# A change to a kernel

A Trainium2 kernel in raw Bass. Each change is traced through the code before it is run; then its result is given, and at the end why.

## The inputs

From the reference program:

~~~python
D_MODEL = 1024
BATCH = 1
SEQ = 512
DEPTH = 1
DEC_BATCH = 1
DEC_SEQ = 1024
PAST_LEN = 128
D_RWKV = 512
RWKV_HEAD = 64
RWKV_HEADS = D_RWKV // RWKV_HEAD
W_LORA = 32
A_LORA = 32
G_LORA = 96
GN_EPS = 64e-5
C_CONV = 512
CONV_W = 31
LN_EPS = 1e-5
N_BRANCHES = 2
N_EXPERTS = 16
D_FF_EXPERT = 1024
CAPACITY_FACTOR = 2
RMS_EPS = 1e-6
RWKV_COLS = 3 * D_RWKV + 2 * W_LORA + 2 * A_LORA + G_LORA
IN_COLS = RWKV_COLS + 2 * C_CONV + N_BRANCHES * D_MODEL
kernel_name = "hybrid_rwkv7_conformer_ec_moe_encoder"
_drawn_inputs = setup_inputs
def setup_inputs(seed: int = 0) -> dict:
    key = jax.random.key(seed)
    ks = jax.random.split(key, 32)
    L, D, E, F = DEPTH, D_MODEL, N_EXPERTS, D_FF_EXPERT
    f32 = jnp.float32
    nrm = lambda k, shape, s: jax.random.normal(k, shape, f32) * s
    return {
        "x_prompt": nrm(ks[0], (BATCH, SEQ, D), 1.0),
        "x_sample": nrm(ks[1], (DEC_BATCH, DEC_SEQ, D), 1.0),
        "norm_mix": 1.0 + nrm(ks[2], (L, D), 0.05),
        "w_in": nrm(ks[3], (L, D, IN_COLS), D ** -0.5),
        "shift_mu_prev": jax.random.uniform(ks[4], (L, RWKV_COLS), f32, 0.0, 0.5),
        "shift_mu_next": jax.random.uniform(ks[5], (L, RWKV_COLS), f32, 0.0, 0.5),
        "decay_w0": jax.random.uniform(ks[6], (L, 2, D_RWKV), f32, -5.0, -1.0),
        "decay_up": nrm(ks[7], (L, 2, W_LORA, D_RWKV), 0.1),
        "iclr_a0": nrm(ks[8], (L, 2, D_RWKV), 0.1),
        "iclr_up": nrm(ks[9], (L, 2, A_LORA, D_RWKV), 0.1),
        "gate_up": nrm(ks[10], (L, G_LORA, D_RWKV), G_LORA ** -0.5),
        "k_k": 0.85 + nrm(ks[11], (L, D_RWKV), 0.05),
        "k_a": 1.0 + nrm(ks[12], (L, D_RWKV), 0.05),
        "r_k": nrm(ks[13], (L, RWKV_HEADS, RWKV_HEAD), 0.1),
        "lnx_w": 1.0 + nrm(ks[14], (L, D_RWKV), 0.05),
        "lnx_b": nrm(ks[15], (L, D_RWKV), 0.02),
        "w_o_rwkv": nrm(ks[16], (L, D_RWKV, D), D_RWKV ** -0.5),
        "dw_kernel": nrm(ks[17], (L, CONV_W, C_CONV), CONV_W ** -0.5),
        "dw_bias": nrm(ks[18], (L, C_CONV), 0.02),
        "conv_ln_w": 1.0 + nrm(ks[19], (L, C_CONV), 0.05),
        "conv_ln_b": nrm(ks[20], (L, C_CONV), 0.02),
        "w_o_conv": nrm(ks[21], (L, C_CONV, D), C_CONV ** -0.5),
        "w_out": nrm(ks[22], (L, D, D), D ** -0.5),
        "norm_ffn": 1.0 + nrm(ks[23], (L, D), 0.05),
        "router_w": nrm(ks[24], (L, D, E), D ** -0.5),
        "router_b": nrm(ks[25], (L, E), 0.01),
        "exp_w_gate": nrm(ks[26], (L, E, D, F), D ** -0.5),
        "exp_w_up": nrm(ks[27], (L, E, D, F), D ** -0.5),
        "exp_w_down": nrm(ks[28], (L, E, F, D), F ** -0.5),
        "norm_final": 1.0 + nrm(ks[29], (D,), 0.05),
    }
def setup_inputs(seed=0):
    import zlib
    import numpy as np
    out = dict(_drawn_inputs(seed))
    spreads = {}
    factors = {'decay_up': 4.592,
     'iclr_a0': 3.725,
     'k_k': 3.644,
     'k_a': 2.898,
     'lnx_w': 3.434,
     'lnx_b': 7.835,
     'dw_bias': 4.051,
     'conv_ln_b': 5.72,
     'router_b': 25.484,
     'conv_ln_w': 3.485,
     'norm_ffn': 2.703}
    for name, (base, spread) in spreads.items():
        noise = np.random.default_rng([zlib.crc32(name.encode()), seed]).standard_normal(out[name].shape)
        drawn = base * np.exp(spread * noise) if base else spread * noise
        out[name] = __import__('jax').numpy.asarray(drawn.astype(out[name].dtype))
    for name, factor in factors.items():
        out[name] = (out[name] * factor).astype(out[name].dtype)
    return out
~~~

## The kernel

This version passes the check below. Parts that the changes do not touch are left out, as marked.

~~~python
import numpy as np
import concourse.bass as bass
from concourse import mybir
from contextlib import ExitStack
F32 = mybir.dt.float32
U32 = mybir.dt.uint32
F32R = mybir.dt.float32r
ALU = mybir.AluOpType
ACT = mybir.ActivationFunctionType
AXIS = mybir.AxisListType
P = 128
D = 1024
KD = D // P
T_PROMPT, T_SAMPLE = 512, 1024
T = T_PROMPT + T_SAMPLE
BLK = 512
NB = T // BLK
DR = 512
HEADS, HD = 8, 64
HP = DR // P
# ... lines 21 to 23 left out
CC = 512
CT = CC // P
# ... lines 26 to 30 left out
CH = 64
# ... lines 32 to 68 left out
    put("eps", np.tile(np.array([[RMS_EPS, GN_EPS, LN_EPS, 0.0]]), (P, 1)))
    t = np.arange(HD)
    for d in range(2):
        after = t[:, None] > t[None, :] if d == 0 else t[:, None] < t[None, :]
# ... lines 73 to 89 left out
class Chain:
    def __init__(self, eng, sem):
        self.eng, self.sem, self.base, self.n = eng, sem, 0, 0
# ... lines 93 to 97 left out
    def link(self, ins):
        self.count(ins)
        self.wait()
# ... lines 101 to 113 left out
def allocate(nc, ctx, g):
    g.sb = lambda name, shape, dt=F32: ctx.enter_context(nc.sbuf_tensor(name, shape, dt))
    g.banks = ctx.enter_context(nc.psum_tensor("bank", [P, 8 * BLK], F32))
    g.bank = [g.banks[:, i * BLK:(i + 1) * BLK] for i in range(8)]
# ... lines 118 to 127 left out
    g.conv_dram = nc.dram_tensor("conv_dram", (P, CT, T), F32).ap()
# ... lines 129 to 180 left out
def project(nc, a, g):
    with ExitStack() as ctx:
        sb = lambda name, shape, dt=F32: ctx.enter_context(nc.sbuf_tensor(name, shape, dt))
        sem = nc.alloc_semaphore
# ... lines 185 to 215 left out
        squared, halved, summed, logged, rooted, normed = (
            sem(f"p_{n}") for n in ("squared", "halved", "summed", "logged", "rooted", "normed"))
# ... lines 218 to 234 left out
        bank = lambda t, b: g.bank[3 * (t % 2) + b]
# ... lines 236 to 238 left out
        tok = lambda b: slice(b * BLK, (b + 1) * BLK)
# ... lines 240 to 267 left out
        with nc.Block() as block:
# ... lines 269 to 360 left out
                            mm = nc.tensor.matmul(g.bank[6 + b % 2][:], g.c("ones"), square[b][h][:, k, :],
                                                  start=(h == 0 and k == 0), stop=(h == 1 and k == many - 1))
# ... lines 363 to 503 left out
            def _(act):
                def high(t):
                    act.wait_ge(w_in, 16 * (t + 1))
                    if t >= 2:
                        act.wait_ge(projected, t - 1)
                    nc.scalar.activation(w_high[t % 2][:], w[:], ACT.Copy).then_inc(w_high_done, 1)
# ... lines 510 to 514 left out
                def root(b):
                    act.wait_ge(summed, 2 * b + 2)
                    act.wait_ge(normed, KD * b)
                    nc.scalar.activation(inv, g.bank[6 + b % 2][:], ACT.Ln, bias=g.c("eps", 0, 1),
                                         scale=1.0 / D).then_inc(logged, 1)
# ... lines 520 to 582 left out
                def rates(p):
                    hp, b, d = piece(p)
                    for n, (out, free) in enumerate(((f0, l_a), (f1, v_b))):
# ... lines 586 to 589 left out
                        nc.scalar.activation(out, unit_bank(number["rate", p, n])[:], ACT.Sigmoid,
                                             bias=g.v(("decay_w0", "iclr_a0")[n], HP * d + hp)).then_inc(a_rate, 1)
# ... lines 592 to 603 left out
                def bonus(q):
                    hp, b = divmod(q, NB)
                    act.wait_ge(m_bonus, q + 1)
                    nc.scalar.activation(g.bonus[:, 4 * b:4 * b + 4, 2 * hp:2 * hp + 2],
                                         unit_bank(number["bonus", q, 0])[:, 0:8].rearrange("p (n h) -> p n h", h=2),
                                         ACT.Copy).then_inc(a_bonus, 1)
                def stage(unit):
# ... lines 611 to 618 left out
                    nc.scalar.activation(TM[m % 2], unit_bank(number[unit])[:].rearrange("p (n c) -> p n c", n=4),
                                         ACT.Copy).then_inc(a_stage, 1)
                def key_squares(hp):
# ... lines 622 to 625 left out
                    for b in range(NB):
                        nc.scalar.activation((f0, f1, f2)[b], nkk[:, tok(b)], ACT.Square).then_inc(a_square, 1)
                def key_norms(hp):
                    for b in range(NB):
                        f = (f0, f1, f2)[b]
                        act.wait_ge(v_max, NB * hp + b + 1)
                        nc.scalar.activation(f, f, ACT.Ln).then_inc(a_norm, 1)
                    for b in range(NB):
                        f = (f0, f1, f2)[b]
                        act.wait_ge(a_norm, 2 * NB * hp + b + 1)
                        nc.scalar.activation(f, f, ACT.Exp, scale=-0.5).then_inc(a_norm, 1)
# ... lines 637 to 669 left out
            def _(dve):
                ch = Chain(dve, dve_step)
                tt, ts, stt = nc.vector.tensor_tensor, nc.vector.tensor_scalar, nc.vector.scalar_tensor_tensor
                def fold(b):
                    for h in range(2):
                        dve.wait_ge(squared, 2 * b + h + 1)
                        v = square[b][h]
                        tt(v[:, 0:2, :], v[:, 0:2, :], v[:, 2:4, :], ALU.add).then_inc(halved, 1)
# ... lines 678 to 682 left out
                def scale(b, ks):
                    for k in ks:
                        stt(x[b][:, k, :], x[b][:, k, :], g.v("norm_mix", k), inv, ALU.mult, ALU.mult).then_inc(normed, 1)
# ... lines 686 to 690 left out
                for b in range(NB):
                    dve.wait_ge(rooted, b + 1)
# ... lines 693 to 751 left out
                def key_normalise(hp):
                    for b in range(NB):
                        dve.wait_ge(a_norm, 2 * NB * hp + NB + b + 1)
                        stt(nkk[:, tok(b)], nkk[:, tok(b)], -1.0, (f0, f1, f2)[b], ALU.mult, ALU.mult).then_inc(v_nkk, 1)
# ... lines 756 to 762 left out
                def factors(p):
# ... lines 764 to 778 left out
                    if d:
                        ch.link(tt(f4, f4, k_first, ALU.add))
                        stt(f4, f4, g.v("r_k", hp), val[:, tok(b)], ALU.mult, ALU.mult).then_inc(v_w, 1)
# ... lines 782 to 807 left out
def scan(nc, a, g):
# ... lines 809 to 813 left out
    with ExitStack() as ctx:
        sb = lambda name, shape, dt=F32: ctx.enter_context(nc.sbuf_tensor(name, shape, dt))
        sem = nc.alloc_semaphore
# ... lines 817 to 831 left out
        XX = many("xx", [P, HP, 2, CH])
# ... lines 833 to 835 left out
        GH = two("gh", [P, HP, 2 * CH])
        FU = two("fu", [P, HEADS, 2, CH])
        YS = many("ys", [P, HEADS * HD])
# ... lines 839 to 844 stand in the diff
        l_g, x_out = [sem(f"s_l_g{s}") for s in range(2)], [sem(f"s_x_out{s}") for s in range(2)]
# ... lines 846 to 850 left out
        bank = g.bank
        banks = g.banks.rearrange("p (k f) -> p k f", f=BLK)
        t_bank = lambda d: bank[d][:, 0:HP * CH].rearrange("p (h c) -> p h c", c=CH)
        x_bank = lambda d: bank[2 + d].rearrange("p (h x c) -> p h x c", x=2, c=CH)
        EARLY, LATE = (4, 5), (6, 7)
# ... lines 856 to 861 stand in the diff
        def chunk_of(d, i):
            return i if d == 0 else NCH - 1 - i
        def inner(d, i):
            at = i % 2 if d == 0 else 1 - i % 2
            return slice(at * CH, (at + 1) * CH)
# ... lines 867 to 875 left out
        with nc.Block() as block:
            @block.sync
            def _(sp):
# ... lines 879 to 931 left out
                def compact(i):
                    m = i // 2
                    sp.wait_ge(x_out[m % 2], 16 * (m // 2 + 1))
                    for d in DIRS:
                        if i >= 2:
                            sp.wait_ge(p_x[d], i - 1)
                        at = ((i % 2) * 2 + d) * HEADS * BLOCKS
# ... lines 939 to 946 stand in the diff
                diagonal(0)
# ... lines 948 to 988 left out
                        values(i + 1)
# ... lines 990 to 995 stand in the diff
                    s = i % 2
# ... lines 997 to 1002 left out
                    else:
                        pe.wait_ge(a_x[d], i * LEVELS + n)
                        x = XX
# ... lines 1006 to 1110 left out
                def body(i):
# ... lines 1112 to 1133 left out
                    if pre:
                        products_c(i + AHEAD)
# ... lines 1136 to 1145 stand in the diff
                    solve(d, NCH - 1)
                for d in DIRS:
# ... lines 1148 to 1151 left out
            def _(act):
                def copy(out, in_):
                    return nc.scalar.activation(out, in_, ACT.Copy)
                def solved(d, i):
# ... lines 1156 to 1158 left out
                    copy(GH[d][:].rearrange("p h c -> p (h c)"), bank[EARLY[d]][:]).then_inc(a_g[d], 1)
# ... lines 1160 to 1168 left out
                def out(d, i):
# ... lines 1170 to 1172 left out
                    copy(YS[d][i % 2][HD:P, :], bank[LATE[d]][HD:P, :]).then_inc(a_y[d], 1)
                def store(d, i):
                    act.wait_ge(a_y[d], i + 1)
                    rows = slice(chunk_of(d, i) * CH, (chunk_of(d, i) + 1) * CH)
                    act.dma_start(g.y_dram[d, rows, :], YS[d][i % 2][HD:P, :]).then_inc(y_out[d][i % 2], 16)
                def receptance(j):
                    for d in DIRS:
                        featured(act, d, j)
                        if j >= RING:
                            act.wait_ge(v_f[d], j - RING + 1)
# ... lines 1183 to 1191 stand in the diff
                    for d in DIRS:
                        level_x(d, i, 0)
# ... lines 1194 to 1207 left out
            def _(pool):
# ... lines 1209 to 1211 left out
                def invert(m):
# ... lines 1213 to 1218 left out
                    for q in range(BASE - 2, 0, -1):
# ... lines 1220 to 1223 left out
                        ch.link(tt(x[:, 0:q, q + 1:BASE], x[:, 0:q, q + 1:BASE], part, ALU.add))
                    nc.gpsimd.tensor_copy(XB[s][:, :, 0, :], x.rearrange("p r c -> p c r")).then_inc(p_c, 1)
                def expand(d, i):
# ... lines 1227 to 1231 left out
                    tt(X0[d][s][:].rearrange("p h x (b c) -> p (h x) b c", c=BASE),
# ... lines 1233 to 1238 stand in the diff
                invert(1)
# ... lines 1240 to 1245 left out
            def _(dve):
# ... lines 1247 to 1286 left out
                def level_n(d, i, n):
                    dve.wait_ge(m_n[d], i * LEVELS + (n + 1))
                    if n >= 1 or i >= 1:
                        dve.wait_ge(m_x[d], i * LEVELS + n)
# ... lines 1291 to 1296 stand in the diff
                    dve.wait_ge(v_c[d], i + 1)
                    dve.wait_ge(l_k[d][i % 2], 16 * (i // 2 + 1))
                    src = banks[:, LATE[0]:LATE[1] + 1, :].rearrange("p r (h x c) -> p h r x c", x=2, c=CH)
                    for x, add in enumerate((PRE[d][i % 2], PY[d][i % RING])):
                        ins = tt(FU[d][:, :, x, :].rearrange("p (h r) c -> p h r c", r=2), src[:, :, :, x, :],
                                 add[:].rearrange("p (h r) c -> p h r c", r=2), ALU.add)
# ... lines 1303 to 1359 left out
MIX_ORDER = (1, 2, 0)
MIX_TILES = 2 * KD
def mixing(nc, a, g):
    QT = BLK // P
    SLOTS = MIX_TILES * NB
    SEG = 2 * E
    with ExitStack() as ctx:
        sb = lambda name, shape, dt=F32: ctx.enter_context(nc.sbuf_tensor(name, shape, dt))
        sem = nc.alloc_semaphore
# ... lines 1369 to 1371 left out
        m_high, m_low = sb("x_m_high", [P, KD, BLK], F32R), sb("x_m_low", [P, KD, BLK], F32R)
        y_high, y_low = sb("x_y_high", [P, HP, BLK], F32R), sb("x_y_low", [P, HP, BLK], F32R)
        c_high, c_low = sb("x_c_high", [P, CT, BLK], F32R), sb("x_c_low", [P, CT, BLK], F32R)
        xt = sb("x_xt", [P, KD, BLK])
# ... lines 1376 to 1382 stand in the diff
        vt = [sb(f"x_vt{j}", [P, DR]) for j in range(QT)]
# ... lines 1384 to 1387 left out
        sg, gup = sb("x_sg", [GLORA, BLK]), sb("x_gup", [GLORA, DR])
# ... lines 1389 to 1391 left out
        lgt = sb("x_lgt", [E, BLK])
# ... lines 1393 to 1404 left out
        sg_in, gup_in, cv_in, ln_in, c_in = (sem(f"x_{n}") for n in ("sg_in", "gup_in", "cv_in", "ln_in", "c_in"))
# ... lines 1406 to 1409 left out
        p_sum, p_weighed, p_shifted = sem("x_p_sum"), sem("x_p_weighed"), sem("x_p_shifted")
# ... lines 1411 to 1419 stand in the diff
        shifted, exped, weighed, aff_t, filled, picked, picked_t, kept = (
# ... lines 1421 to 1423 left out
        tok = lambda n: slice(MIX_ORDER[n] * BLK, (MIX_ORDER[n] + 1) * BLK)
        rows = lambda n, q: slice(MIX_ORDER[n] * BLK + q * P, MIX_ORDER[n] * BLK + (q + 1) * P)
        cols = lambda q: slice(q * P, (q + 1) * P)
# ... lines 1427 to 1431 left out
        small_bank, turn_bank = g.bank[4], g.bank[6]
        gate_bank = lambda q: g.bank[(5, 7)[q % 2]]
        x_bank = g.banks[:, 5 * BLK:7 * BLK]
# ... lines 1435 to 1441 stand in the diff
            def _(sp):
# ... lines 1443 to 1446 left out
                def load_gates(i):
# ... lines 1448 to 1450 left out
                    sp.dma_start(ga[i % 3][:], gates[0, j, :, tok(n)]).then_inc(g_in[i % 3], 16)
                    sp.dma_start(gb[i % 3][:], gates[1, j, :, tok(n)]).then_inc(g_in[i % 3], 16)
                def load_x0(i):
# ... lines 1454 to 1456 left out
                    sp.dma_start(x0[i % 3][:], a["xT"][:, o, tok(n)]).then_inc(x0_in[i % 3], 16)
                def load_y(n, q):
                    t = QT * n + q
                    if n >= 1:
                        sp.wait_ge(turned, t - QT + 1)
                    sp.dma_start(ya[q][:], g.y_dram[0, rows(n, q), :]).then_inc(y_in[q], 16)
                    sp.dma_start(vt[q][:], g.v_tok[rows(n, q), :]).then_inc(y_in[q], 16)
                def load_yb(n, q):
                    t = QT * n + q
                    if t >= 2:
                        sp.wait_ge(p_sum, t - 1)
                    sp.dma_start(yb[q % 2][:], g.y_dram[1, rows(n, q), :]).then_inc(yb_in[q % 2], 16)
                def load_sg(n):
                    if n >= 1:
                        sp.wait_ge(gate, QT * n)
                    sp.dma_start(sg[:], g.sg_dram[:, tok(n)]).then_inc(sg_in, 16)
                def load_cv(n):
                    if n >= 1:
                        sp.wait_ge(c_split, CT * n)
                    sp.dma_start(cv[:], g.conv_dram[:, :, tok(n)]).then_inc(cv_in, 16)
                def store_x(n, q):
                    sp.wait_ge(x_copied, QT * n + q + 1)
                    sp.dma_start(g.xacc[rows(n, q), :], x_at(n, q)).then_inc(x_stored[q % 2], 16)
# ... lines 1480 to 1492 stand in the diff
                load_yb(0, 2)
                load_yb(0, 3)
# ... lines 1495 to 1527 left out
            def _(pool):
# ... lines 1529 to 1532 left out
                def both(n, q):
# ... lines 1534 to 1536 left out
                    tt(ya[q][:], ya[q][:], yb[q % 2][:], ALU.add).then_inc(p_sum, 1)
                def weigh(n, q):
                    t = QT * n + q
                    pool.wait_ge(normed, t + 1)
                    tt(ya[q][:], ya[q][:], lnw[:], ALU.mult).then_inc(p_weighed, 1)
                    pool.wait_ge(extra, t + 1)
                    tt(vt[q][:], vt[q][:], lnb[:], ALU.add).then_inc(p_shifted, 1)
                def conv_low(n, i):
                    pool.wait_ge(c_high_done, CT * n + i + 1)
                    tt(c_low[:, i, :], cv[:, i, :], c_high[:, i, :].bitcast(F32), ALU.subtract).then_inc(c_split, 1)
# ... lines 1547 to 1556 left out
                pool.dma_start(rw[:], a["router_w"]).then_inc(c_in, 16)
                pool.dma_start(rb[:], a["router_b"].to_broadcast([P, E])).then_inc(c_in, 16)
                pool.dma_start(norm[:], a["norms"][0:1, :].to_broadcast([P, D])).then_inc(c_in, 16)
# ... lines 1560 to 1572 stand in the diff
                for s in range(SLOTS):
                    n, j = divmod(s, MIX_TILES)
# ... lines 1575 to 1581 left out
                pool.wait_ge(c_in, 48)
# ... lines 1583 to 1585 left out
            def _(pe):
                def gate_up(n, q):
# ... lines 1588 to 1594 left out
                    elif n == 1:
                        pe.wait_ge(done, QT * n - 1 + q)
                    nc.tensor.matmul(gate_bank(q)[:], sg[:, cols(q)], gup[:], start=True, stop=True).then_inc(gate, 1)
                def turn(n, q):
# ... lines 1599 to 1602 left out
                    if t >= 1:
                        pe.wait_ge(y_split, t)
# ... lines 1605 to 1632 stand in the diff
                        mm.then_inc(scored, 1)
                def turn_logits(n):
                    pe.wait_ge(lg_copied, n + 1)
# ... lines 1636 to 1674 left out
                def branches(s, n, j):
# ... lines 1676 to 1681 left out
                    for i in range(CT):
                        if j == 0:
                            pe.wait_ge(c_split, CT * n + i + 1)
# ... lines 1685 to 1690 left out
                def out(s, n, o):
# ... lines 1692 to 1696 left out
                    for k in range(KD):
                        if o == 0:
                            pe.wait_ge(m_split, KD * n + k + 1)
# ... lines 1700 to 1709 stand in the diff
                gate_up(0, 3)
                turn(0, 2)
                turn(0, 3)
                for s in range(SLOTS):
                    n, j = divmod(s, MIX_TILES)
                    more, back = n + 1 < NB, n >= 1
                    if j < KD:
# ... lines 1717 to 1719 left out
                        if j < QT and back:
# ... lines 1721 to 1732 stand in the diff
                        if o >= 1:
# ... lines 1734 to 1736 left out
                        if not more and o == KD - 2:
                            turn_picks(1, top, first)
                        if more:
# ... lines 1740 to 1752 left out
            def _(act):
                def high(s):
                    act.wait_ge(w_in[s % 2], 16 * (s // 2 + 1))
                    if s >= 2:
                        act.wait_ge(tiles, s - 1)
                    nc.scalar.activation(w_high[s % 2][:], w[s % 2][:], ACT.Copy).then_inc(w_high_done, 1)
                def mix_high(n, j):
                    i = KD * n + j
                    act.wait_ge(mixed, i + 1)
# ... lines 1762 to 1792 stand in the diff
                    nc.scalar.activation(small[q][:, 2, :], small[q][:, 1, :], ACT.Sqrt, bias=g.c("eps", 1, 1),
                                         scale=1.0 / HD).then_inc(rooted, 1)
                def y_top(n, q):
# ... lines 1796 to 1798 left out
                    nc.scalar.activation(y_high[:, :, cols(q)], turn_bank.rearrange("p (h c) -> p h c", c=P), ACT.Copy)\
                      .then_inc(y_high_done, 1)
                def logits_out(n):
                    act.wait_ge(scored, n + 1)
                    nc.scalar.activation(lgt[:], small_bank[0:E, :], ACT.Copy).then_inc(lg_copied, 1)
                def x_square(n, q):
# ... lines 1805 to 1815 left out
                    nc.scalar.activation(junk[:], bank, ACT.Square, accum_out=rs[:, 0, q:q + 1]).then_inc(x_squared, 1)
                def x_copy(n, q):
# ... lines 1818 to 1822 left out
                    nc.scalar.activation(x[q % 2][:], x_bank, ACT.Copy).then_inc(x_copied, 1)
                def x_root(n, q):
                    act.wait_ge(x_squared, QT * n + q + 1)
                    nc.scalar.activation(rs[:, 1, q:q + 1], rs[:, 0, q:q + 1], ACT.Sqrt, bias=g.c("eps", 0, 1),
                                         scale=1.0 / D).then_inc(x_rooted, 1)
                def exponent(n):
# ... lines 1829 to 1846 stand in the diff
                for q in range(1, QT):
                    y_top(0, q)
                for s in range(SLOTS):
                    n, j = divmod(s, MIX_TILES)
                    more, back = n + 1 < NB, n >= 1
                    if s >= 1 and s + 1 < SLOTS:
                        high(s + 1)
                    if 1 <= j <= KD:
                        mix_high(n, j - 1)
                    if back:
# ... lines 1857 to 1861 left out
                            x_root(n - 1, j - 1)
# ... lines 1863 to 1878 stand in the diff
                            y_top(n + 1, j - 12)
# ... lines 1880 to 1886 left out
            def _(dve):
                ch = Chain(dve, dve_step)
                tt, ts, stt = nc.vector.tensor_tensor, nc.vector.tensor_scalar, nc.vector.scalar_tensor_tensor
                def mix(n, j):
# ... lines 1891 to 1898 left out
                    tt(ga[i % 3][:], ga[i % 3][:], gb[i % 3][:], ALU.add).then_inc(mixed, 1)
# ... lines 1900 to 1903 left out
                def add_x(n, o):
# ... lines 1905 to 1910 left out
                    tt(xt[:, o, :], out_bank(o)[:], x0[i % 3][:], ALU.add).then_inc(x_done, 1)
                def centre(n, q):
                    dve.wait_ge(p_sum, QT * n + q + 1)
                    ch.link(nc.vector.tensor_reduce(small[q][:, 0, :], heads(ya[q]), AXIS.X, ALU.add))
                    stt(heads(ya[q]), each(small[q][:, 0, :]), -1.0 / HD, heads(ya[q]), ALU.mult, ALU.add)\
                        .then_inc(centred, 1)
                def variance(n, q):
                    dve.wait_ge(squared, QT * n + q + 1)
                    nc.vector.tensor_reduce(small[q][:, 1, :], heads(sq[q]), AXIS.X, ALU.add).then_inc(summed, 1)
                def normalise(n, q):
# ... lines 1921 to 1923 left out
                    dve.wait_ge(rooted, t + 1)
                    ch.link(nc.vector.reciprocal(small[q][:, 3, :], small[q][:, 2, :]))
                    tt(heads(ya[q]), heads(ya[q]), each(small[q][:, 3, :]), ALU.mult).then_inc(normed, 1)
                def finish(n, q):
# ... lines 1928 to 1930 left out
                    ch.link(tt(ya[q][:], ya[q][:], vt[q][:], ALU.add))
                    dve.wait_ge(gate, t + 1)
                    tt(ya[q][:], gate_bank(q)[:], ya[q][:], ALU.mult).then_inc(done, 1)
                def y_rest(n, q):
# ... lines 1935 to 1950 stand in the diff
                def x_copy(n, q):
# ... lines 1952 to 1956 left out
                def x_invert(n, q):
                    dve.wait_ge(x_rooted, QT * n + q + 1)
                    nc.vector.reciprocal(rs[:, 2, q:q + 1], rs[:, 1, q:q + 1]).then_inc(inverted, 1)
                    dve.wait_ge(inverted, QT * n + q + 1)
                def x_norm(n, q):
                    t = QT * n + q
                    dve.wait_ge(x_copied, t + 1)
                    stt(h[q % 2][:], x[q % 2][:], rs[:, 2, q:q + 1], norm[:], ALU.mult, ALU.mult).then_inc(h_done, 1)
# ... lines 1965 to 1992 left out
                def join(best, where, first, pick, rest, diff, here, far, width):
# ... lines 1994 to 1998 left out
                    ch.link(nc.vector.tensor_copy(rest[here, :], first[far, :]))
                    ch.link(stt(diff[here, :], rest[here, back], float(width), first[here, :], ALU.add, ALU.subtract))
                    ch.link(tt(diff[here, :], diff[here, :], pick[here, :], ALU.mult))
                    stt(first[here, :], rest[here, back], float(width), diff[here, :], ALU.add, ALU.subtract)\
                        .then_inc(picked, 1)
                def keep(n):
                    dve.wait_ge(picked_t, 2 - n)
                    r = slice(0, CAP[n])
                    nc.vector.tensor_copy(g.gate[r, n, :], score_bank[r, 0:E])
# ... lines 2008 to 2020 stand in the diff
                finish(0, 0)
# ... lines 2022 to 2033 left out
                dve.wait_ge(c_in, 48)
# ... lines 2035 to 2038 left out
                for s in range(SLOTS):
                    n, j = divmod(s, MIX_TILES)
                    more, back = n + 1 < NB, n >= 1
# ... lines 2042 to 2049 left out
                    if back:
# ... lines 2051 to 2055 left out
                        if j == 5:
                            weights(n - 1)
# ... lines 2058 to 2069 stand in the diff
                        if 0 <= at < QT:
                            centre(n + 1, at)
# ... lines 2072 to 2075 left out
                        if at in (1, 2):
                            for i in range(2):
                                conv_low(n + 1, 2 * (at - 1) + i)
# ... lines 2079 to 2103 left out
def experts(nc, a, g):
    SLOTS = CAP[0] + CAP[1]
    UNITS, RING = 12, 6
    with ExitStack() as ctx:
        sb = lambda name, shape, dt=F32: ctx.enter_context(nc.sbuf_tensor(name, shape, dt))
        sem = nc.alloc_semaphore
# ... lines 2110 to 2113 left out
        xt = sb("e_xt", [P, KD, 2, SLOTS], F32R)
# ... lines 2115 to 2127 left out
        up_done, copied, summed, silu_done, hid_done, hid_high_done, hid_split = (
            sem(f"e_{n}") for n in ("up_done", "copied", "summed", "silu_done", "hid_done", "hid_high_done", "hid_split"))
# ... lines 2130 to 2138 left out
        squared, rooted, inverted, normed = (sem(f"e_{n}") for n in ("squared", "rooted", "inverted", "normed"))
# ... lines 2140 to 2143 left out
        with nc.Block() as block:
            @block.sync
            def _(sp):
# ... lines 2147 to 2158 left out
                for t in range(NT):
                    sp.wait_ge(normed, t + 1)
# ... lines 2161 to 2164 left out
            def _(pool):
# ... lines 2166 to 2171 left out
                def add(e):
                    apart(pool, g, scaled, 4 * e + 4)
                    for n in range(2):
                        pool.indirect_dma_start(g.xacc, bass.IndirectOffsetOnAxis(ap=put[n][:], axis=0), ye[n][:],
                                                None, compute_op=ALU.add).then_inc(added, 16)
# ... lines 2177 to 2270 left out
            def _(act):
                def weights_high(e, n):
# ... lines 2273 to 2279 left out
                    nc.scalar.activation(w_high[n % RING][:], w[n % RING][:], ACT.Copy).then_inc(w_high_done, 1)
                def hidden_high(e, f):
                    act.wait_ge(hid_done, e * FT + (f + 1))
                    nc.scalar.activation(hid_parts[:, f, 0:SLOTS], hid[f % 2][:], ACT.Copy).then_inc(hid_high_done, 1)
                def tokens_high(e, q):
                    act.wait_ge(turned, e * 4 + (q + 1))
                    nc.scalar.activation(xt[:, 2 * q:2 * q + 2, 0, :],
                                         g.bank[4 + q][:, 0:2 * SLOTS].rearrange("p (k c) -> p k c", k=2),
                                         ACT.Copy).then_inc(x_high, 1)
# ... lines 2289 to 2295 left out
                def square(t):
                    act.wait_ge(x_in[t], 16)
                    if t:
                        act.wait_ge(squared, t)
                    nc.scalar.activation(junk[:], x_out[t], ACT.Square, accum_out=stats[:, t, 0:1]).then_inc(squared, 1)
                def root(lo, hi):
                    act.wait_ge(squared, hi)
                    nc.scalar.activation(stats[:, lo:hi, 1], stats[:, lo:hi, 0], ACT.Sqrt, bias=g.c("eps", 0, 1),
                                         scale=1.0 / D).then_inc(rooted, 1)
                def row_root(n):
# ... lines 2306 to 2310 left out
                    nc.scalar.activation(stats[r, t, 1:2], stats[r, t, 0:1], ACT.Sqrt, bias=g.c("eps", 0, 1, rows=r),
                                         scale=1.0 / D).then_inc(row_rooted, 1)
# ... lines 2313 to 2359 left out
            def _(dve):
# ... lines 2361 to 2382 left out
                def scale(e):
# ... lines 2384 to 2556 left out
~~~

## The check

Each version is built for the chip and then run in the instruction-level simulator with its race detector on. The run must end, and the outputs must be finite and agree with the reference within bounds. A version can fail by a data race, a semaphore race, a deadlock, NaN or inf, wrong values, a read of memory that it has not written, or a refusal by the build. The simulator fills memory that was never written with NaN and refuses most reads of bytes that still belong to an earlier tile.

## Change 1, to the kernel above

~~~diff
--- before.py
+++ after.py
@@ -839,6 +839,19 @@
         GB = [sb(f"gb{s}", [P, BASE, BASE]) for s in range(2)]
         XB = [sb(f"xb{s}", [P, BASE, 2, BASE]) for s in range(2)]
         outer, outer_v = sb("outer", [P, BASE, BASE]), sb("outer_v", [P, BASE, BASE])
+        cv_own = sb("cv_own", [P, CT, BLK])
+        flat3 = lambda v: v.rearrange("p a b -> p (a b)")
+        flat4 = lambda v: v.rearrange("p a b c -> p (a b c)")
+        CV = [[cv_own[:, i, :] for i in range(CT)],
+              [YS[i // 2][i % 2][:] for i in range(CT)],
+              [flat4(FU[i // 2][:])[:, (i % 2) * BLK:(i % 2 + 1) * BLK] for i in range(CT)]]
+        CSQ = [flat3(GH[i][:]) for i in range(2)]
+        c_mu, c_inv = flat4(XX[0][1][:]), flat4(XX[1][1][:])
+        c_in = [sem(f"s_c_in{n}") for n in range(NB)]
+        c_sum, c_mean, c_centred, c_squared, c_var, c_logged, c_rooted, c_normed, c_silu, c_out = (
+            sem(f"s_c_{n}") for n in ("sum", "mean", "centred", "squared", "var", "logged", "rooted", "normed", "silu",
+                                      "out"))
+        c_pieces = (1, CT, 2)
         mask_in, decayed = sem("s_mask_in"), sem("s_decayed")
         l_f, l_t, l_k, l_v, l_x, y_out = (sems4(n) for n in ("l_f", "l_t", "l_k", "l_v", "l_x", "y_out"))
         g_out = sems4("g_out")
@@ -856,6 +869,7 @@
         FILL = [EARLY, (0, 1), (2, 3)]
         def pair_of(j, part):
             return FILL[(3 * j + part) % 3] if j < AHEAD else EARLY
+        tok = lambda n: slice(n * BLK, (n + 1) * BLK)
         def mk(name, at=0, n=None):
             base, full = CON[name]
             return masks[:, base - N_CON + at:base - N_CON + at + (full if n is None else n)]
@@ -939,8 +953,22 @@
                         src = g.x_dram[m, at:at + HEADS * BLOCKS, :]
                         sp.dma_start(XC[d][i % 2][:].rearrange("p h x c -> p h (x c)"),
                                      src.rearrange("(h k) (p e) -> (k p) h e", h=HP, p=BASE)).then_inc(l_x[d][i % 2], 16)
+                def convolved(n):
+                    of = g.conv_dram[:, :, tok(n)]
+                    if n == 0:
+                        sp.dma_start(cv_own[:], of).then_inc(c_in[n], 16)
+                    elif n == 1:
+                        for i in range(CT):
+                            sp.dma_start(CV[n][i], of[:, i, :]).then_inc(c_in[n], 16)
+                    else:
+                        for j in range(2):
+                            sp.dma_start(flat4(FU[j][:]).rearrange("p (i t) -> p i t", i=2), of[:, 2 * j:2 * j + 2, :])\
+                              .then_inc(c_in[n], 16)
                 features(0)
+                convolved(0)
                 features(1)
+                convolved(1)
+                convolved(2)
                 for i in range(2):
                     for d in DIRS:
                         lower(d, i)
@@ -990,6 +1018,7 @@
                 for d in DIRS:
                     for s in range(2):
                         sp.wait_ge(y_out[d][s], 16 * NCH // 2)
+                sp.wait_ge(c_out, 16 * sum(c_pieces))
             @block.tensor
             def _(pe):
                 def level_n(d, i, n):
@@ -1136,10 +1165,28 @@
                     if post:
                         state(1, i - 1)
                 pe.wait_ge(g.s_const, 32)
+                def conv_sum(n):
+                    pe.wait_ge(c_in[n], 16 * c_pieces[n])
+                    if n >= 1:
+                        pe.wait_ge(c_mean, n)
+                    for i in range(CT):
+                        mm = nc.tensor.matmul(bank[LATE[0]][:], g.c("ones"), CV[n][i], start=(i == 0), stop=(i == CT - 1))
+                    mm.then_inc(c_sum, 1)
+                def conv_var(n):
+                    if n >= 1:
+                        pe.wait_ge(c_logged, n)
+                    for i in range(CT):
+                        pe.wait_ge(c_squared, CT * n + i + 1)
+                        nc.tensor.matmul(bank[LATE[1]][:], g.c("ones"), CSQ[i % 2], start=(i == 0), stop=(i == CT - 1))\
+                          .then_inc(c_var, 1)
                 for j in range(AHEAD):
                     for d in DIRS:
                         products(d, j)
                     products_c(j)
+                    if j < NB:
+                        conv_sum(j)
+                    if j >= 1:
+                        conv_var(j - 1)
                 for i in range(NCH):
                     body(i)
                 for d in DIRS:
@@ -1183,9 +1230,53 @@
                         for par, r in enumerate(ROWS):
                             ins = copy(PY[d][j % RING][0:HD, par::2, :], AR[d][j // 2 % 2][r, :, 1, inner(d, j)])
                         ins.then_inc(a_r[d], 1)
+                def conv_mean(n):
+                    act.wait_ge(c_sum, n + 1)
+                    act.wait_ge(c_normed, CT * n)
+                    nc.scalar.activation(c_mu, bank[LATE[0]][:], ACT.Copy, scale=-1.0 / CC).then_inc(c_mean, 1)
+                def conv_squares(n):
+                    for i in range(CT):
+                        act.wait_ge(c_centred, CT * n + i + 1)
+                        if CT * n + i >= 2:
+                            act.wait_ge(c_var, CT * n + i - 1)
+                        nc.scalar.activation(CSQ[i % 2], CV[n][i], ACT.Square).then_inc(c_squared, 1)
+                def conv_root(n):
+                    act.wait_ge(c_var, CT * n + CT)
+                    act.wait_ge(c_normed, CT * n)
+                    nc.scalar.activation(c_inv, bank[LATE[1]][:], ACT.Ln, bias=g.c("eps", 2, 1), scale=1.0 / CC)\
+                      .then_inc(c_logged, 1)
+                    act.wait_ge(c_logged, n + 1)
+                    nc.scalar.activation(c_inv, c_inv, ACT.Exp, scale=-0.5).then_inc(c_rooted, 1)
+                def conv_silu(n):
+                    for i in range(CT):
+                        act.wait_ge(c_normed, CT * n + i + 1)
+                        nc.scalar.activation(CV[n][i], CV[n][i], ACT.Silu, bias=g.v("conv_ln_b", i),
+                                             scale=g.v("conv_ln_w", i)).then_inc(c_silu, 1)
+                def conv_store(n):
+                    act.wait_ge(c_silu, CT * n + CT)
+                    of = g.conv_dram[:, :, tok(n)]
+                    if n == 0:
+                        act.dma_start(of, cv_own[:]).then_inc(c_out, 16)
+                    elif n == 1:
+                        for i in range(CT):
+                            act.dma_start(of[:, i, :], CV[n][i]).then_inc(c_out, 16)
+                    else:
+                        for j in range(2):
+                            act.dma_start(of[:, 2 * j:2 * j + 2, :], flat4(FU[j][:]).rearrange("p (i t) -> p i t", i=2))\
+                               .then_inc(c_out, 16)
                 for j in range(AHEAD):
                     receptance(j)
+                    if j < NB:
+                        conv_mean(j)
+                        conv_squares(j)
+                    if j >= 1:
+                        conv_root(j - 1)
+                for n in range(NB):
+                    conv_silu(n)
+                    conv_store(n)
                 for i in range(NCH):
+                    if i == 1:
+                        act.wait_ge(c_out, 16 * sum(c_pieces))
                     if i >= 1:
                         for d in DIRS:
                             solved(d, i - 1)
@@ -1233,6 +1324,19 @@
                        XC[d][s][:].rearrange("p h x c -> p (h x) c").unsqueeze(2).to_broadcast([P, 2 * HP, BLOCKS, BASE]),
                        own, ALU.mult).then_inc(p_x[d], 1)
                 pool.wait_ge(mask_in, 16)
+                def conv_centre(n):
+                    pool.wait_ge(c_mean, n + 1)
+                    for i in range(CT):
+                        tt(CV[n][i], CV[n][i], c_mu, ALU.add).then_inc(c_centred, 1)
+                def conv_scale(n):
+                    pool.wait_ge(c_rooted, n + 1)
+                    for i in range(CT):
+                        tt(CV[n][i], CV[n][i], c_inv, ALU.mult).then_inc(c_normed, 1)
+                conv_centre(0)
+                for n in range(1, NB):
+                    conv_scale(n - 1)
+                    conv_centre(n)
+                conv_scale(NB - 1)
                 for i in range(2):
                     for d in DIRS:
                         expand(d, i)
@@ -1291,6 +1395,8 @@
                     tt(T1[d][:], t_bank(d), ident, ALU.add).then_inc(v_t[d], 1)
                 def summed(d, i):
                     dve.wait_ge(m_f[d], i + 1)
+                    if i == 0:
+                        dve.wait_ge(c_out, 16 * sum(c_pieces))
                     if i >= 1:
                         dve.wait_ge(m_s[d], i)
                     dve.wait_ge(a_r[d], i + 1)
@@ -1376,7 +1482,7 @@
         ga = [sb(f"x_ga{j}", [P, BLK]) for j in range(3)]
         gb = [sb(f"x_gb{j}", [P, BLK]) for j in range(3)]
         x0 = [sb(f"x_x0{j}", [P, BLK]) for j in range(3)]
-        cv, cinv = sb("x_cv", [P, CT, BLK]), sb("x_cinv", [P, BLK])
+        cv = sb("x_cv", [P, CT, BLK])
         sq = [sb(f"x_sq{i}", [P, BLK]) for i in range(CT)]
         ya = [sb(f"x_ya{j}", [P, DR]) for j in range(QT)]
         yb = [sb(f"x_yb{j}", [P, DR]) for j in range(2)]
@@ -1411,9 +1517,7 @@
         centred, squared, summed, rooted, normed, extra, done, gate, turned, y_high_done, y_split = (
             sem(f"x_{n}") for n in ("centred", "squared", "summed", "rooted", "normed", "extra", "done", "gate",
                                     "turned", "y_high_done", "y_split"))
-        c_mean, c_centred, c_squared, c_var, c_rooted, c_normed, c_silu, c_high_done, c_split = (
-            sem(f"x_c_{n}") for n in ("mean", "centred", "squared", "var", "rooted", "normed", "silu", "high_done",
-                                      "split"))
+        c_high_done, c_split = sem("x_c_high_done"), sem("x_c_split")
         scored, lg_copied, lg_turned, x_turned, x_squared, x_copied, x_summed, x_rooted, h_done = (
             sem(f"x_{n}") for n in ("scored", "lg_copied", "lg_turned", "x_turned", "x_squared", "x_copied",
                                     "x_summed", "x_rooted", "h_done"))
@@ -1435,7 +1539,6 @@
         score_bank = g.bank[7]
         spare = cv[:].rearrange("p i t -> p (i t)")
         x_at = lambda n, q: x[q % 2][:] if n < NB - 1 or q < 2 else spare[:, (q - 2) * D:(q - 1) * D]
-        conv_sq = lambda n, i: sq[i][:] if n else xt[:, i, :]
         end_bank = lambda q: (x_bank, g.banks[:, 0:2 * BLK])[q % 2]
         with nc.Block() as block:
             @block.sync
@@ -1480,13 +1583,13 @@
                 def store_h(n, q):
                     sp.wait_ge(h_done, QT * n + q + 1)
                     sp.dma_start(g.h2[rows(n, q), :], h[q % 2][:]).then_inc(h_stored[q % 2], 16)
-                load_cv(0)
                 load_y(0, 0)
                 load_yb(0, 0)
+                load_y(0, 1)
+                load_yb(0, 1)
+                load_cv(0)
                 load_sg(0)
                 sp.dma_start(gup[:], a["gate_up"]).then_inc(gup_in, 16)
-                load_y(0, 1)
-                load_yb(0, 1)
                 load_y(0, 2)
                 load_w(0)
                 load_y(0, 3)
@@ -1560,13 +1663,15 @@
                 both(0, 0)
                 both(0, 1)
                 pool.wait_ge(ln_in, 32)
+                for i in range(2):
+                    conv_low(0, i)
                 weigh(0, 0)
                 both(0, 2)
                 weigh(0, 1)
                 low(0)
                 both(0, 3)
                 weigh(0, 2)
-                for i in range(CT):
+                for i in range(2, CT):
                     conv_low(0, i)
                 weigh(0, 3)
                 low(1)
@@ -1605,28 +1710,11 @@
                     for hp in range(HP):
                         mm = nc.tensor.transpose(turn_bank[:, cols(hp)], ya[q][:, cols(hp)], g.c("ident"))
                     mm.then_inc(turned, 1)
-                def mean(n):
-                    pe.wait_ge(cv_in, 16 * (n + 1))
-                    if n >= 2:
-                        pe.wait_ge(lg_copied, n - 1)
-                    elif n == 1:
-                        pe.wait_ge(c_rooted, 1)
-                    for i in range(CT):
-                        mm = nc.tensor.matmul(small_bank[:], g.c("ones"), cv[:, i, :], start=(i == 0),
-                                              stop=(i == CT - 1))
-                    mm.then_inc(c_mean, 1)
-                def var(n):
-                    pe.wait_ge(c_centred, CT * (n + 1))
-                    for i in range(CT):
-                        pe.wait_ge(c_squared, CT * n + i + 1)
-                        mm = nc.tensor.matmul(small_bank[:], g.c("ones"), conv_sq(n, i), start=(i == 0), stop=(i == CT - 1))
-                    mm.then_inc(c_var, 1)
                 def logits(n, k):
                     pe.wait_ge(x_done, KD * n + k + 1)
                     if k == 0:
-                        pe.wait_ge(c_rooted, min(n + 2, NB))
-                        if n == NB - 1:
-                            pe.wait_ge(lg_copied, NB - 1)
+                        if n >= 1:
+                            pe.wait_ge(lg_copied, n)
                     mm = nc.tensor.matmul(small_bank[0:E, :], rw[:, k, :], xt[:, k, :], start=(k == 0),
                                           stop=(k == KD - 1))
                     if k == KD - 1:
@@ -1700,10 +1788,8 @@
                         mm = product(out_bank(o), s, k, m_high, m_low, k == 0, k == KD - 1, k)
                     mm.then_inc(tiles, 1)
                 pe.wait_ge(g.s_const, 32)
-                mean(0)
                 gate_up(0, 0)
                 gate_up(0, 1)
-                var(0)
                 turn(0, 0)
                 gate_up(0, 2)
                 turn(0, 1)
@@ -1721,12 +1807,8 @@
                             turn_x(n - 1, j)
                         if j == 1 and back:
                             turn_logits(n - 1)
-                        if j == 2 and more:
-                            mean(n + 1)
                         if j == 6 and back:
                             turn_aff(n - 1)
-                        if j == 4 and more:
-                            var(n + 1)
                     else:
                         o = j - KD
                         out(s, n, o)
@@ -1762,31 +1844,16 @@
                     if n >= 1 and j == 0:
                         act.wait_ge(tiles, MIX_TILES * n)
                     nc.scalar.activation(m_high[:, j, :], ga[i % 3][:], ACT.Copy).then_inc(m_high_done, 1)
-                def conv_squares(n):
-                    for i in range(CT):
-                        act.wait_ge(c_centred, CT * n + i + 1)
-                        if n >= 1:
-                            act.wait_ge(summed, QT * n)
-                        nc.scalar.activation(conv_sq(n, i), cv[:, i, :], ACT.Square).then_inc(c_squared, 1)
-                def conv_root(n):
-                    act.wait_ge(c_var, n + 1)
-                    nc.scalar.activation(cinv[:], small_bank[:], ACT.Sqrt, bias=g.c("eps", 2, 1), scale=1.0 / CC)\
-                      .then_inc(c_rooted, 1)
-                def conv_silu(n):
-                    for i in range(CT):
-                        act.wait_ge(c_normed, CT * n + i + 1)
-                        nc.scalar.activation(cv[:, i, :], cv[:, i, :], ACT.Silu, bias=g.v("conv_ln_b", i),
-                                             scale=g.v("conv_ln_w", i)).then_inc(c_silu, 1)
                 def conv_high(n):
                     if n >= 1:
                         act.wait_ge(tiles, MIX_TILES * (n - 1) + KD)
                     for i in range(CT):
-                        act.wait_ge(c_silu, CT * n + i + 1)
+                        act.wait_ge(cv_in, 16 * (n + 1))
                         nc.scalar.activation(c_high[:, i, :], cv[:, i, :], ACT.Copy).then_inc(c_high_done, 1)
                 def square(n, q):
                     act.wait_ge(centred, QT * n + q + 1)
                     if n >= 1:
-                        act.wait_ge(c_var, n + 1)
+                        act.wait_ge(summed, QT * (n - 1) + q + 1)
                     nc.scalar.activation(sq[q][:], ya[q][:], ACT.Square).then_inc(squared, 1)
                 def root(n, q):
                     act.wait_ge(summed, QT * n + q + 1)
@@ -1829,18 +1896,15 @@
                     act.wait_ge(shifted, n + 1)
                     nc.scalar.activation(lg[:], lg[:], ACT.Exp).then_inc(exped, 1)
                 act.wait_ge(g.s_const, 32)
-                conv_squares(0)
                 square(0, 0)
+                conv_high(0)
                 square(0, 1)
                 root(0, 0)
-                conv_root(0)
+                high(0)
                 root(0, 1)
                 square(0, 2)
-                conv_silu(0)
-                high(0)
                 root(0, 2)
                 square(0, 3)
-                conv_high(0)
                 root(0, 3)
                 y_top(0, 0)
                 high(1)
@@ -1863,16 +1927,10 @@
                         if j == 5:
                             exponent(n - 1)
                     if more:
-                        if j == 3:
-                            conv_squares(n + 1)
-                        if j == 5:
-                            conv_root(n + 1)
                         if KD + 1 <= j < KD + 1 + QT:
                             root(n + 1, j - KD - 1)
                         if KD <= j < KD + QT:
                             square(n + 1, j - KD)
-                        if j == 7:
-                            conv_silu(n + 1)
                         if j == KD + 1:
                             conv_high(n + 1)
                         if 12 <= j < 12 + QT:
@@ -1935,16 +1993,6 @@
                     dve.wait_ge(y_high_done, QT * n + q + 1)
                     tt(y_low[:, :, cols(q)], turn_bank.rearrange("p (h c) -> p h c", c=P),
                        y_high[:, :, cols(q)].bitcast(F32), ALU.subtract).then_inc(y_split, 1)
-                def conv_centre(n):
-                    dve.wait_ge(c_mean, n + 1)
-                    for i in range(CT):
-                        stt(cv[:, i, :], small_bank[:], -1.0 / CC, cv[:, i, :], ALU.mult, ALU.add).then_inc(c_centred, 1)
-                def conv_invert(n):
-                    dve.wait_ge(c_rooted, n + 1)
-                    ch.link(nc.vector.reciprocal(cinv[:], cinv[:]))
-                def conv_normalise(n):
-                    for i in range(CT):
-                        tt(cv[:, i, :], cv[:, i, :], cinv[:], ALU.mult).then_inc(c_normed, 1)
                 def conv_low(n, i):
                     dve.wait_ge(c_high_done, CT * n + i + 1)
                     tt(c_low[:, i, :], cv[:, i, :], c_high[:, i, :].bitcast(F32), ALU.subtract).then_inc(c_split, 1)
@@ -2008,13 +2056,10 @@
                     ts(g.index[r, n, :], score_bank[r, E:2 * E], float(T_PROMPT * n), None, ALU.add).then_inc(kept, 1)
                 pairs, lead, tail = slice(0, 48), slice(0, E), slice(SEG, SEG + E)
                 dve.wait_ge(g.s_const, 32)
-                conv_centre(0)
                 centre(0, 0)
                 centre(0, 1)
                 variance(0, 0)
                 normalise(0, 0)
-                conv_invert(0)
-                conv_normalise(0)
                 variance(0, 1)
                 normalise(0, 1)
                 centre(0, 2)
@@ -2058,12 +2103,6 @@
                         if j == 7:
                             fill(n - 1)
                     if more:
-                        if j == 3:
-                            conv_centre(n + 1)
-                        if j == 5:
-                            conv_invert(n + 1)
-                        if j == 6:
-                            conv_normalise(n + 1)
                         at = j - KD
                         if 1 <= at <= QT:
                             variance(n + 1, at - 1)
~~~

### Trace

1. Hunks in diff order.
- Scan allocation: adds `cv_own` (4*512*4 = 8192 bytes per partition). `CV[1]` aliases the four `YS` tiles, `CV[2]` halves of `FU`, `CSQ` is `GH`, and `c_mu`/`c_inv` are `XX[0][1]`/`XX[1][1]`. Adds three `c_in` and ten `c_*` semaphores, and `c_pieces = (1, 4, 2)`.
- `tok`: 512-token slices.
- sync: `convolved(n)` loads `conv_dram`; a final wait on `c_out` 112.
- tensor: `conv_sum` into bank 6, `conv_var` into bank 7, in the `AHEAD` loop.
- scalar: `conv_mean`, `conv_squares`, `conv_root` in the `AHEAD` loop, then `conv_silu` and `conv_store`; a `c_out` wait at i == 1.
- gpsimd: `conv_centre` and `conv_scale` before `expand`.
- vector: `summed` waits on `c_out` at i == 0.
- Mixing: drops `cinv`, the convolution norm and its semaphores; reorders loads and prologue calls; `conv_high` waits on `cv_in`; `logits` waits on `lg_copied`, and `square` on `summed`.

2. Shapes of the aliases. `XX` is [P, 4, 2, 64], so 512 columns. `GH` is [P, 4, 128], so 512. `FU` is [P, 8, 2, 64], so 1024, two halves of 512. `YS` is [P, 512]. Every view matches one `[P, BLK]` piece. The Pool operands `CV`, `c_mu` and `c_inv` are all SBUF, which GpSimd may use. Banks 6 and 7 are touched only by TensorE and ScalarE in the new code.

3. Loads. `c_in[0]` reaches 16, `c_in[1]` 64, `c_in[2]` 32. `pe.wait_ge(c_in[n], 16 * c_pieces[n])` asks for 16, 64 and 32, the full totals. Sharing a semaphore among several DMAs is harmless when only the total is awaited. Pool's first `c_centred` write follows `c_mean`, which follows `c_sum`, so it comes after the load.

4. Trip j = 0. PE runs `conv_sum(0)`, giving `c_sum` = 1. ScalarE runs `conv_mean(0)`: `c_sum` >= 1 is met and `c_normed` >= 0 is met, so `c_mean` = 1. Pool's `conv_centre(0)` then brings `c_centred` to 4. ScalarE's `conv_squares(0)` does i = 0 and 1 with no `c_var` wait, so `c_squared` = 2. At i = 2 it waits for `c_var` >= 1.

5. Does that wait at i = 2 already stop everything? `conv_var(0)` sits in PE's trip j = 1, behind `products(d, 1)`, `products_c(1)` and `conv_sum(1)`. `conv_sum(1)` needs `c_in[1]` 64 and `c_mean` >= 1, both met. The waits inside `products` are left out. `receptance` increments only `a_r`, whose one printed waiter is `summed`. Granting that the products proceed, `conv_sum(1)` makes `c_sum` = 2. `conv_var(0)` then makes `c_var` 1 and 2, ScalarE squares pieces 2 and 3, and `c_squared` = 4, `c_var` = 4.

6. Trip j = 1 on ScalarE. The loop body is `receptance(j)`, then `conv_mean(j)`, `conv_squares(j)`, and only then `if j >= 1: conv_root(j - 1)`. `conv_mean(1)` first meets `act.wait_ge(c_sum, n + 1)`, value 2, satisfied. Next it meets `act.wait_ge(c_normed, CT * n)`, which is 4.

7. Who raises `c_normed`? Its only increment is in Pool's `conv_scale`: `tt(CV[n][i], CV[n][i], c_inv, ALU.mult).then_inc(c_normed, 1)`. Pool's order is `conv_centre(0)`, then `conv_scale(0)`, which begins with `pool.wait_ge(c_rooted, n + 1)`, value 1. At this point `c_normed` is 0.

8. Who raises `c_rooted`? Only `conv_root`, at its `Exp` activation. The first call, `conv_root(0)`, is in ScalarE's trip j = 1, after `conv_mean(1)` and `conv_squares(1)`. ScalarE's stream is ordered and the wait blocks it. Thus ScalarE waits for `c_normed` 4, Pool waits for `c_rooted` 1, and the instruction that supplies 1 lies behind ScalarE's own wait.

9. Could another call of `conv_root` come earlier? At j = 0 the guard `if j >= 1` skips it, and no other call is printed. The ScalarE lines before this loop are left out only around older definitions, and `conv_root` is new in this hunk. Does the value of `AHEAD` matter? With two or more trips the loop reaches `conv_mean(1)`. With one trip no `conv_root` runs, and `conv_squares(0)` waits at i = 2 for `c_var` >= 1 for ever. Neither value escapes.

10. Consequences. PE's trip j = 2 has `conv_sum(2)` waiting on `c_mean` >= 2, which never comes. Vector's `summed` at i == 0 needs `c_out` 112, never reached. Sync stops at its waits as well.

11. Reuse of the aliases. `GH` and `YS` writes in `solved` and `out` lie behind ScalarE's `c_out` wait at i == 1, and `FU` writes behind the wait in `summed`. `XX` writes by `level_x` follow `conv_silu(2)`, whose `c_normed` >= 12 covers Pool's last read of `c_inv`. For bank 7, the last read is `conv_root(2)`; the later PE write that `m_f` reports is in left-out lines. That remains open, but it would come after the stall.

12. Space. The addition is 8192 bytes in scan; the scan total cannot be formed from the printed lines. Mixing shrinks by 2048 bytes.

13. Mixing. `small_bank` loses its convolution users. `logits(n, 0)` with n >= 1 waits for `lg_copied` n, which covers the read of the previous logits. `square` for n >= 1 waits for `summed` 4(n-1)+q+1, which covers the old read of `sq[q]`. `conv_high` waits for `cv_in` 16(n+1), and `load_cv(n)` waits for `c_split` 4n. The calls `conv_low(0, 0..3)` total four increments, as before. These places close.

14. Ranking. The cycle in steps 6 to 8 is fixed by program order, holds on every schedule, and is met in the second prologue trip of scan. Any race on bank 7 would need later instructions that never run. The forecast is a deadlock between ScalarE at `act.wait_ge(c_normed, 4)` and Pool at `pool.wait_ge(c_rooted, 1)`.

Verdict before the run: it deadlocks (chance of passing: 2 in 100).

### Result

The version deadlocked.

~~~text
DeadlockException: Deadlock detected!
simulate(): machine quiescent with 45 timeline(s) still parked — deadlock:
  core 0 I-12740: parked on SemWait { wait: SyncWait { sync_type: semaphore, id: 112, ant_name: Some("s_c_normed"), wait_mode: sem_ge_imm, wait_value: Some(4), wait_reg: None }, receive_overhead_ns: 8 }
  core 0 I-13609: parked on SemWait { wait: SyncWait { sync_type: semaphore, id: 111, ant_name: Some("s_c_rooted"), wait_mode: sem_ge_imm, wait_value: Some(1), wait_reg: None }, receive_overhead_ns: 35 }
[cut]
~~~

## Trying a fix

Steps 6 to 8 found it: the parked `s_c_normed` wait for 4 fits ScalarE's `conv_mean(1)`, and `s_c_rooted` for 1 is Pool's `conv_scale(0)`. A repair must put `conv_root(j - 1)` ahead of `conv_mean(j)`; the waits themselves protect `c_mu` and `c_inv`.

~~~diff
--- before.py
+++ after.py
@@ -1267,9 +1267,9 @@
                 for j in range(AHEAD):
                     receptance(j)
+                    if j >= 1:
+                        conv_root(j - 1)
                     if j < NB:
                         conv_mean(j)
                         conv_squares(j)
-                    if j >= 1:
-                        conv_root(j - 1)
                 for n in range(NB):
                     conv_silu(n)
~~~

`conv_root(0)` needs `c_var` 4, which TensorE supplies in trip 1 after `conv_sum(1)`; that asks only for `c_mean` 1. Pool then raises `c_normed` to 4 and `conv_mean(1)` proceeds; trip 2 repeats this with 8. The last root needs a trip j = 3, so `AHEAD` is likely 4. No count or space total changes. Left-out waits in `products` and the first later writes of bank 7 remain the risk. Chance of passing: 82 in 100.

The patched version passed the check.

The run confirms that the reordering clears the deadlock and that the left-out waits and the later writes of bank 7, both named as risks, allow it; it was not run on a chip. It cures the fault and adds no order that the waits did not already ask for: `c_normed` 4, which `conv_mean(1)` awaits, already follows `conv_root(0)`. "must" is too strong: with `c_centred` awaited in place of `c_normed` in `conv_mean`, the root could stand just before `conv_squares`, by the code. "only" is false: `conv_sum(1)` also awaits `c_in[1]` 64.

## Why change 1 failed

The deciding rule is that each engine issues its stream in order and a blocked wait holds what follows; the order of the calls is in the code. Before the change, mixing's `mean(1)` waited for `c_rooted` 1, but `conv_root(0)` stood in ScalarE's prologue, ahead of the slot loop. The Trainium skill's "Debugging Trainium Hangs" lists unsatisfiable semaphore waits as a cause of hangs, so a chip would hang too (not run).

The trace in hindsight. The forecast was right, and steps 6 to 8 decided it. Step 5 rested on left-out waits in `products`; the result settles that TensorE got far enough for both parked waits to be the named ones. Step 9 covered the unprinted `AHEAD`, and the parked value 4 shows that trip j = 1 was reached. The bank 7 reuse in step 11 was left open by the deadlock; the patch adds no line for it, and the patched version passed the race detector.

To carry over. When work for several blocks is interleaved across engines, write out each engine's prologue and its trips until every guard has opened (here the cycle shows in the second trip; the first alone shows no cycle), and check, for each wait, that the call which leads to its increment does not stand later on the waiting engine's own stream.
